# Peer query projection rebuilt as split high/low float32r matmuls, with a wider PSUM bank rotation and re-timed adaLN loads

A Trainium2 kernel in raw Bass, reviewed for correctness before it was run.

## The reference

~~~python
import math
import jax, jax.numpy as jnp
from jax import lax
import numpy as np
D_MODEL = 2048
BATCH = 1
SEQ = 256
DEPTH = 1
SB_HEADS = 8
SB_HEAD_DIM = 128
SB_WIDTH = SB_HEADS * SB_HEAD_DIM
MLA_HEADS = 8
MLA_NOPE_DIM = 128
MLA_ROPE_DIM = 64
MLA_V_DIM = 128
MLA_Q_RANK = 512
MLA_KV_RANK = 256
MLA_WIDTH = MLA_HEADS * MLA_V_DIM
MLA_QK_DIM = MLA_NOPE_DIM + MLA_ROPE_DIM
MIX_WIDTH = SB_WIDTH + MLA_WIDTH
ROPE_THETA = 10000.0
Q_BLOCK = 128
IN_PROJ_WIDTH = 3 * SB_WIDTH + MLA_Q_RANK + MLA_KV_RANK + MLA_ROPE_DIM
IN_SPLITS = [SB_WIDTH, 2 * SB_WIDTH, 3 * SB_WIDTH, 3 * SB_WIDTH + MLA_Q_RANK,
             3 * SB_WIDTH + MLA_Q_RANK + MLA_KV_RANK]
PEER_HEADS = 8
PEER_N_KEYS = 128
PEER_N_EXPERTS = PEER_N_KEYS * PEER_N_KEYS
PEER_QUERY_DIM = 256
PEER_HALF = PEER_QUERY_DIM // 2
PEER_TOPK = 16
PEER_CHUNK = 128
NORM_EPS = 1e-6
kernel_name = "hymba_sba_mla_peer_adaln_block"
def rmsnorm(x, g):
    xf = x.astype(jnp.float32)
    y = xf * lax.rsqrt(jnp.mean(xf * xf, axis=-1, keepdims=True) + NORM_EPS)
    return (y * g.astype(jnp.float32)).astype(x.dtype)
def rope_tables(positions, dtype):
    inv_freq = ROPE_THETA ** (-jnp.arange(0, MLA_ROPE_DIM, 2, dtype=jnp.float32) / MLA_ROPE_DIM)
    ang = positions.astype(jnp.float32)[..., None] * inv_freq
    return jnp.cos(ang).astype(dtype), jnp.sin(ang).astype(dtype)
def apply_rope(x, cos, sin):
    half = x.shape[-1] // 2
    x1, x2 = x[..., :half], x[..., half:]
    return jnp.concatenate([x1 * cos - x2 * sin, x2 * cos + x1 * sin], axis=-1)
def stick_breaking_attention(q, k, v):
    seq = q.shape[1]
    scale = SB_HEAD_DIM ** -0.5
    outs = []
    for blk in range(seq // Q_BLOCK):
        start = blk * Q_BLOCK
        end = start + Q_BLOCK
        z = jnp.einsum('bqhd,bkhd->bhqk', q[:, start:end], k[:, :end]).astype(jnp.float32) * scale
        t_idx = start + jnp.arange(Q_BLOCK)[:, None]
        s_idx = jnp.arange(end)[None, :]
        mask = s_idx < t_idx
        log_one_minus = jnp.where(mask, jax.nn.log_sigmoid(-z), 0.0)
        between = lax.cumsum(log_one_minus, axis=3, reverse=True) - log_one_minus
        weights = jnp.where(mask, jnp.exp(jax.nn.log_sigmoid(z) + between), 0.0)
        outs.append(jnp.einsum('bhqk,bkhd->bqhd', weights.astype(v.dtype), v[:, :end]))
    return jnp.concatenate(outs, axis=1)
def mla_attention(q_nope, q_pe, k_nope, k_pe, v):
    seq = q_nope.shape[1]
    scale = MLA_QK_DIM ** -0.5
    outs = []
    for blk in range(seq // Q_BLOCK):
        start = blk * Q_BLOCK
        end = start + Q_BLOCK
        s = (jnp.einsum('bqhd,bkhd->bhqk', q_nope[:, start:end], k_nope[:, :end])
             + jnp.einsum('bqhr,bkr->bhqk', q_pe[:, start:end], k_pe[:, :end]))
        s = s.astype(jnp.float32) * scale
        t_idx = start + jnp.arange(Q_BLOCK)[:, None]
        s_idx = jnp.arange(end)[None, :]
        s = jnp.where(s_idx <= t_idx, s, -jnp.inf)
        p = jax.nn.softmax(s, axis=-1)
        outs.append(jnp.einsum('bhqk,bkhd->bqhd', p.astype(v.dtype), v[:, :end]))
    return jnp.concatenate(outs, axis=1)
def peer_ffn(h, w_q, keys1, keys2, u_tab, v_tab):
    b, s, d = h.shape
    q = jnp.einsum('bsd,dq->bsq', h, w_q).reshape(b, s, PEER_HEADS, 2, PEER_HALF)
    s1 = jnp.einsum('bshq,hnq->bshn', q[..., 0, :], keys1)
    s2 = jnp.einsum('bshq,hnq->bshn', q[..., 1, :], keys2)
    v1, i1 = lax.top_k(s1, PEER_TOPK)
    v2, i2 = lax.top_k(s2, PEER_TOPK)
    cand = (v1[..., :, None] + v2[..., None, :]).reshape(b, s, PEER_HEADS, PEER_TOPK * PEER_TOPK)
    cand_idx = (i1[..., :, None] * PEER_N_KEYS + i2[..., None, :]).reshape(b, s, PEER_HEADS, PEER_TOPK * PEER_TOPK)
    best, pos = lax.top_k(cand, PEER_TOPK)
    expert_idx = jnp.take_along_axis(cand_idx, pos, axis=-1)
    gates = jax.nn.softmax(best.astype(jnp.float32), axis=-1).astype(h.dtype)
    n_blk = (b * s) // PEER_CHUNK
    hc = h.reshape(n_blk, PEER_CHUNK, d)
    ic = expert_idx.reshape(n_blk, PEER_CHUNK, PEER_HEADS, PEER_TOPK)
    gc = gates.reshape(n_blk, PEER_CHUNK, PEER_HEADS, PEER_TOPK)
    def block_fn(args):
        hx, ix, gx = args
        u = jnp.take(u_tab, ix, axis=0)
        act = jax.nn.gelu(jnp.einsum('chkd,cd->chk', u, hx), approximate=False)
        vv = jnp.take(v_tab, ix, axis=0)
        return jnp.einsum('chk,chkd->cd', gx * act, vv)
    y = lax.map(block_fn, (hc, ic, gc))
    return y.reshape(b, s, d)
def setup_inputs(seed: int = 0) -> dict:
    key = jax.random.key(seed)
    ks = jax.random.split(key, 24)
    f32 = jnp.float32
    D = D_MODEL
    def nrm(k, shape, scale):
        return jax.random.normal(k, shape, f32) * scale
    def gain(k, shape):
        return 1.0 + 0.02 * jax.random.normal(k, shape, f32)
    offset = jax.random.randint(ks[2], (BATCH, 1), 0, 1024, dtype=jnp.int32)
    positions = (offset + jnp.arange(SEQ, dtype=jnp.int32)[None, :]).astype(jnp.int32)
    return {
        "x": nrm(ks[0], (BATCH, SEQ, D), 1.0),
        "c": nrm(ks[1], (BATCH, D), 1.0),
        "positions": positions,
        "w_ada": nrm(ks[3], (DEPTH, D, 6 * D), D ** -0.5),
        "b_ada": nrm(ks[4], (DEPTH, 6 * D), 0.02),
        "norm1_g": gain(ks[5], (DEPTH, D)),
        "w_in": nrm(ks[6], (DEPTH, D, IN_PROJ_WIDTH), D ** -0.5),
        "mla_q_norm_g": gain(ks[7], (DEPTH, MLA_Q_RANK)),
        "w_uq": nrm(ks[8], (DEPTH, MLA_Q_RANK, MLA_HEADS * MLA_QK_DIM), MLA_Q_RANK ** -0.5),
        "mla_kv_norm_g": gain(ks[9], (DEPTH, MLA_KV_RANK)),
        "w_ukv": nrm(ks[10], (DEPTH, MLA_KV_RANK, MLA_HEADS * (MLA_NOPE_DIM + MLA_V_DIM)), MLA_KV_RANK ** -0.5),
        "out_norm_sba_g": gain(ks[11], (DEPTH, SB_WIDTH)),
        "out_norm_mla_g": gain(ks[12], (DEPTH, MLA_WIDTH)),
        "w_o": nrm(ks[13], (DEPTH, MIX_WIDTH, D), MIX_WIDTH ** -0.5),
        "norm2_g": gain(ks[14], (DEPTH, D)),
        "w_peer_q": nrm(ks[15], (DEPTH, D, PEER_HEADS * PEER_QUERY_DIM), D ** -0.5),
        "peer_keys1": nrm(ks[16], (DEPTH, PEER_HEADS, PEER_N_KEYS, PEER_HALF), PEER_HALF ** -0.5),
        "peer_keys2": nrm(ks[17], (DEPTH, PEER_HEADS, PEER_N_KEYS, PEER_HALF), PEER_HALF ** -0.5),
        "peer_u": nrm(ks[18], (DEPTH, PEER_N_EXPERTS, D), D ** -0.5),
        "peer_v": nrm(ks[19], (DEPTH, PEER_N_EXPERTS, D), PEER_HEADS ** -0.5),
        "final_norm_g": gain(ks[20], (D,)),
    }
def reference(x, c, positions, w_ada, b_ada, norm1_g, w_in, mla_q_norm_g, w_uq, mla_kv_norm_g, w_ukv,
              out_norm_sba_g, out_norm_mla_g, w_o, norm2_g, w_peer_q, peer_keys1, peer_keys2,
              peer_u, peer_v, final_norm_g):
    b, s, d = x.shape
    cos, sin = rope_tables(positions, x.dtype)
    c_act = jax.nn.silu(c)
    for l in range(DEPTH):
        mod = (c_act @ w_ada[l] + b_ada[l])[:, None, :]
        sh1, sc1, g1, sh2, sc2, g2 = jnp.split(mod, 6, axis=-1)
        h = rmsnorm(x, norm1_g[l]) * (1.0 + sc1) + sh1
        proj = h @ w_in[l]
        sq, sk, sv, cq, ckv, kr = jnp.split(proj, IN_SPLITS, axis=-1)
        sb_out = stick_breaking_attention(
            sq.reshape(b, s, SB_HEADS, SB_HEAD_DIM),
            sk.reshape(b, s, SB_HEADS, SB_HEAD_DIM),
            sv.reshape(b, s, SB_HEADS, SB_HEAD_DIM)).reshape(b, s, SB_WIDTH)
        q = (rmsnorm(cq, mla_q_norm_g[l]) @ w_uq[l]).reshape(b, s, MLA_HEADS, MLA_QK_DIM)
        q_nope = q[..., :MLA_NOPE_DIM]
        q_pe = apply_rope(q[..., MLA_NOPE_DIM:], cos[:, :, None, :], sin[:, :, None, :])
        kv = (rmsnorm(ckv, mla_kv_norm_g[l]) @ w_ukv[l]).reshape(b, s, MLA_HEADS, MLA_NOPE_DIM + MLA_V_DIM)
        k_nope = kv[..., :MLA_NOPE_DIM]
        v_mla = kv[..., MLA_NOPE_DIM:]
        k_pe = apply_rope(kr, cos, sin)
        mla_out = mla_attention(q_nope, q_pe, k_nope, k_pe, v_mla).reshape(b, s, MLA_WIDTH)
        mixed = jnp.concatenate([rmsnorm(sb_out, out_norm_sba_g[l]),
                                 rmsnorm(mla_out, out_norm_mla_g[l])], axis=-1) @ w_o[l]
        x = x + g1 * mixed
        h2 = rmsnorm(x, norm2_g[l]) * (1.0 + sc2) + sh2
        x = x + g2 * peer_ffn(h2, w_peer_q[l], peer_keys1[l], peer_keys2[l], peer_u[l], peer_v[l])
    return rmsnorm(x, final_norm_g)
_drawn_inputs = setup_inputs
def setup_inputs(seed=0):
    import zlib
    import numpy as np
    out = dict(_drawn_inputs(seed))
    spreads = {}
    factors = {'norm1_g': 3.943,
     'mla_q_norm_g': 8.0,
     'mla_kv_norm_g': 4.349,
     'out_norm_sba_g': 14.246,
     'out_norm_mla_g': 14.623,
     'norm2_g': 10.403,
     'final_norm_g': 8.47}
    for name, (base, spread) in spreads.items():
        noise = np.random.default_rng([zlib.crc32(name.encode()), seed]).standard_normal(out[name].shape)
        drawn = base * np.exp(spread * noise) if base else spread * noise
        out[name] = __import__('jax').numpy.asarray(drawn.astype(out[name].dtype))
    for name, factor in factors.items():
        out[name] = (out[name] * factor).astype(out[name].dtype)
    return out
~~~

## The kernel before

This version passed the check below.

Parts that the change does not touch are left out, as marked.

~~~python
import math
from contextlib import ExitStack
import numpy as np
import concourse.bass as bass
from concourse import mybir
ALU = mybir.AluOpType
ACT = mybir.ActivationFunctionType
AX = mybir.AxisListType
F32 = mybir.dt.float32
F32R = mybir.dt.float32r
I32 = mybir.dt.int32
U32 = mybir.dt.uint32
P = 128
D = 2048
KC = D // P
T = 256
TT = T // P
H = 8
QR, KVR, ROPE, HALF = 512, 256, 64, 32
NK = 128
TOPK = 16
SB_SCALE = 128 ** -0.5
MLA_SCALE = 192 ** -0.5
EPS = 1e-6
NEG = -1e30
NTILES = NK
QP = P // 4
KB = 1024
def build(nc, x, c, positions, w_ada, b_ada, norm1_g, w_in, mla_q_norm_g, w_uq, mla_kv_norm_g,
# ... lines 30 to 32 left out
    nc_sem = lambda name: ctx.enter_context(nc.semaphore(name))
    BASE = 16512
    A, B, C, E = BASE, BASE + 128 * KB, BASE + 172 * KB, BASE + 196 * KB
# ... lines 36 to 135 left out
    ps = nc.alloc_psum_tensor("ps", [P, 8, 512], F32)
    x2_dram = nc.dram_tensor("x2_scratch", (P, TT * D), F32, kind="Internal").ap()
    g2_dram = nc.dram_tensor("g2_scratch", (1, D), F32, kind="Internal").ap()
    filled = [nc_sem(f"bank{b}_filled") for b in range(8)]
    emptied = [nc_sem(f"bank{b}_emptied") for b in range(8)]
    unit, used = {}, [0] * 8
    def plan(names, banks):
        for k, name in enumerate(names):
            b = banks[k % len(banks)]
            unit[name] = (b, used[b])
            used[b] += 1
    def take(pe, name):
        b, o = unit[name]
        if o:
            pe.wait_ge(emptied[b], o)
        return ps[:, b, :]
    def fill(ins, name):
        ins.then_inc(filled[unit[name][0]], 1)
    def full(eng, name):
# ... lines 155 to 157 left out
    def empty(ins, name):
        ins.then_inc(emptied[unit[name][0]], 1)
    def copied(eng, name):
        b, o = unit[name]
        eng.wait_ge(emptied[b], o + 1)
    class Steps:
        def __init__(self, name):
# ... lines 165 to 169 left out
        def wait(self, eng, n=None):
            eng.wait_ge(self.sem, self.n if n is None else n)
    vec_steps, act_steps, pool_steps = Steps("vector_steps"), Steps("scalar_steps"), Steps("gpsimd_steps")
    ada_view = w_ada[0].rearrange("(kc p) n -> p kc n", p=P)
# ... lines 174 to 195 left out
    KH = KC // 2
    HALVED = 8
    ada_part_loaded = [nc_sem(f"ada_part{a}_loaded") for a in range(2)]
    ada_half_summed = nc_sem("ada_half_summed")
    def ada_load(eng, k):
        slot = item[f"ada{k}"][0]
        load(eng, f"ada{k}", (ring[slot][:, :].rearrange("p (kc n) -> p kc n", kc=KC),
                              ada_view[:, :, 512 * k:512 * k + 512]))
    def ada_load_parts(eng, k, first=False, parts=(0, 1)):
        for a in parts:
            if not first:
                eng.wait_ge(*((ada_half_summed, k - HALVED), (ada_summed, k))[a])
            eng.dma_start(ring[2][:, 4096 * a:4096 * a + 4096].rearrange("p (kc n) -> p kc n", kc=KH),
                          ada_view[:, KH * a:KH * a + KH, 512 * k:512 * k + 512]).then_inc(ada_part_loaded[a], 16)
    def ada_sum(k, acc=acc, chunks=range(KC)):
        dve = nc.vector
        a = acc[:, k % 2, :]
# ... lines 213 to 218 left out
        for kc in chunks:
            if k >= HALVED and kc % KH == 0:
                dve.wait_ge(ada_part_loaded[kc // KH], 16 * (k - HALVED + 1))
            if kc == 0:
                ins = nc.vector.tensor_scalar(a, w[:, 0, :], cact[:, 0:1], None, ALU.mult)
# ... lines 224 to 229 left out
            elif kc < KC - 1:
                vec_steps.add(ins)
                vec_steps.wait(dve)
        if kc == KC - 1:
            ins.then_inc(ada_summed, 1)
    def ada_cols(k, acc=acc):
        pe = nc.tensor
        pe.wait_ge(ada_summed, k + 1)
# ... lines 238 to 241 left out
    ada_bias = nc_sem("ada_bias_added")
    def ada_finish(part, count):
        nc.vector.wait_ge(ada_columns, 4 * (part + count))
        lo, hi = KC * part, KC * (part + count)
        nc.vector.tensor_tensor(modc[:, lo:hi], ps[:, 7, lo:hi], vcA[:, 32 + lo:32 + hi],
# ... lines 247 to 249 left out
    IN_ITEMS = [("cq", 3 * n_in, 512), ("ckv", 3 * n_in + QR, KVR + ROPE),
# ... lines 251 to 257 left out
    const_ready, vec_loaded, x_loaded, pos_loaded = map(nc_sem, ("const_ready", "vec_loaded", "x_loaded", "pos_loaded"))
    silu_exp, silu_ready, mod1_ready, row_var, row_std, row_rstd = map(
        nc_sem, ("silu_exp", "silu_ready", "mod1_ready", "row_var", "row_std", "row_rstd"))
    for k in range(8):
        plan_load(f"ada{k}", 1 + k % 2, (ada_summed, k + 1))
    plan(["vecA", "vecB"], [0, 1])
    names = [f"hT{u}" for u in range(8)]
    for name, _, _ in IN_ITEMS:
        names += [f"{name}_{i}" for i in range(2)]
    names += ["cqT0", "cqT1", "ckvT", "kpeT"] + [f"uq{u}" for u in range(4)] + ["qpe0", "qpe1"]
    names += [f"kn{u}" for u in range(4)] + [f"vm{u}" for u in range(4)] + ["qpeT0", "qpeT1"]
    plan(names, [2, 3, 4, 5, 6, 0, 1])
    for k, (name, _, _) in enumerate(IN_ITEMS):
        plan_load(name, k % 2, unit_read(f"{name}_1"))
    plan_load("w_uq", 0, unit_read("qpe1"))
    plan_load("w_ukv", 1, unit_read("vm3"))
    attention_order = []
    for k in range(2 * H + 4):
        attention_order += [f"{kind}{k - lag}" for kind, lag in (("z", 0), ("r", 2), ("o", 4)) if 0 <= k - lag < 2 * H]
    plan(attention_order, [0, 1, 2, 3, 4])
    plan([f"gb{g}" for g in range(4)] + [f"w{n}_{t}" for n in range(4) for t in range(TT)]
         + [f"h2T{u}" for u in range(8)] + [f"kT{u}" for u in range(4)] + ["p0"]
         + [f"{w}{u + (w == 'p')}" for u in range(7) for w in ("p", "sc")] + ["sc7", "g2r"], [0, 1, 2, 3, 4])
    for n in range(4):
        plan_load(f"w_o{n}", n % 2, unit_read(f"w{n}_1"))
    for n in range(4):
        plan_load(f"w_pq{n}", n % 2, unit_read(f"p{2 * n + 1}"), pieces=4)
    x_view = x[0].rearrange("(t p) d -> p t d", p=P)
    VA = [(norm1_g, 0, 16), (norm2_g, 16, 16), (b_ada, 32, 96)]
    VB = [(c, 0, 16), (mla_q_norm_g, 16, 4), (mla_kv_norm_g, 20, 2), (out_norm_sba_g, 22, 8), (out_norm_mla_g, 30, 8)]
    inv_freq = (np.float32(10000.0) ** (-np.arange(0, ROPE, 2, dtype=np.float32) / np.float32(ROPE))).astype(np.float32)
    with nc.Block() as block:
        @block.sync
        def _(sp):
            for k, vecs in enumerate((VA, VB)):
                for v, r, n in vecs:
                    sp.dma_start(vrow[r:r + n, k, :], v[0].rearrange("(r q) -> r q", q=P)).then_inc(vec_loaded, 16)
            sp.dma_start(xs[:, :, :], x_view).then_inc(x_loaded, 16)
            for k in range(8):
                ada_load(sp, k)
            name, col, width = IN_ITEMS[0]
            load_group(sp, name, win_view, col, width, KC)
        @block.gpsimd
        def _(pool):
            with nc.allow_non_contiguous_dma(reason="256 positions"):
                pool.dma_start(posi[:, :], positions[0].rearrange("(t p) -> p t", p=P)).then_inc(pos_loaded, 16)
            st_ = pool_steps
            st_.add(nc.gpsimd.memset(ident[:, :], 0.0))
# ... lines 306 to 308 left out
            st_.add(nc.gpsimd.memset(mask_mla[:, :], 0.0))
            st_.wait(pool)
            st_.add(nc.gpsimd.affine_select(out=ident[:, :], in_=ident[:, :], compare_op=ALU.not_equal, fill=1.0,
                                            base=0, pattern=[[-1, P]], channel_multiplier=1))
# ... lines 313 to 325 left out
            st_.add(nc.gpsimd.iota(iota16[:, :], [[1, TOPK]], base=0, channel_multiplier=0,
                                   allow_small_or_imprecise_dtypes=True))
            st_.wait(pool)
            nc.gpsimd.memset(kpad[:, :, :, :], 0.0).then_inc(const_ready, 1)
        @block.tensor
        def _(pe):
# ... lines 332 to 354 left out
        def _(dve):
# ... lines 356 to 360 left out
            vec_steps.add(nc.vector.tensor_scalar_add(cact[:, :], cact[:, :], 1.0))
            vec_steps.wait(dve)
            vec_steps.add(nc.vector.reciprocal(cact[:, :], cact[:, :]))
            vec_steps.wait(dve)
            vec_steps.add(nc.vector.tensor_tensor(cact[:, :], cact[:, :], vcB[:, 0:KC], ALU.mult))
            vec_steps.wait(dve)
            for k in range(8):
                ada_sum(k)
# ... lines 369 to 383 left out
    def load_wpq(eng, n):
        w = ring[item[f"w_pq{n}"][0]][:, :].rearrange("p (b n) -> p b n", b=KC)
        load(eng, f"w_pq{n}", *((w[QP * a:QP * a + QP], wpq_view[a, :, :, 512 * n:512 * n + 512]) for a in range(4)))
    def group(eng, name, width, kc):
        return loaded(eng, name)[:, 0:kc * width].rearrange("p (kc n) -> p kc n", kc=kc)
    def contract(pe, name, half, lhs, rhs, kc):
        for k in range(kc):
            ins = nc.tensor.matmul(half, lhs(k), rhs(k), start=(k == 0), stop=(k == kc - 1))
        return ins
    with nc.Block() as block:
# ... lines 394 to 399 left out
        @block.gpsimd
        def _(pool):
            for k in range(8, 16):
                ada_load_parts(pool, k, first=(k == 8))
# ... lines 404 to 552 left out
        def _(dve):
# ... lines 554 to 570 left out
            MAGIC = 1.5 * 2 ** 23
# ... lines 572 to 628 left out
    JOBS = 2 * H
# ... lines 630 to 633 left out
    SCALED, DECAY, WEIGHT = 0, 1, 2
    PROB, PROBT = 0, 1
# ... lines 636 to 639 left out
    with nc.Block() as block:
# ... lines 641 to 646 left out
        @block.gpsimd
        def _(pool):
            ada_load_parts(pool, 16)
        @block.tensor
        def _(pe):
# ... lines 652 to 663 left out
            def middle(j):
# ... lines 665 to 671 left out
                else:
                    pe.wait_ge(probs_ready, j // 2 + 1)
                    for b in range(3):
                        ins = nc.tensor.transpose(bank[:, P * b:P * b + P], ma[k][:, PROB, P * b:P * b + P], ident[:, :])
                fill(ins, f"r{j}")
            def values(j):
                h, k = j // 2, (j // 2) % 2
                if j % 2 == 0:
                    pe.wait_ge(weights_ready, h + 1)
                    w, val = za[k][:, WEIGHT, :], sbv
                else:
                    copied(pe, f"r{j}")
                    w, val = ma[k][:, PROBT, :], vm
                bank = take(pe, f"o{j}")
                nc.tensor.matmul(bank[:, 0:T], val[:, 0, P * h:P * h + P], w[:, 0:T], start=True, stop=False)
                fill(nc.tensor.matmul(bank[:, P:T], val[:, 1, P * h:P * h + P], w[:, T:T + P], start=False, stop=True),
                     f"o{j}")
            def squares(j):
                pe.wait_ge(squares_ready, j + 1)
                nc.tensor.matmul(ps[:, 6 - j % 2, 0:T], ones[:, :], sq[:, j % 2, :], start=(j < 2),
                                 stop=(j >= JOBS - 2)).then_inc(squares_summed, 1)
            for b in (5, 6):
                pe.wait_ge(emptied[b], used[b])
            for k in range(JOBS + 5):
                for stage, j in steps(k, (0, scores), (2, middle), (4, values), (5, squares)):
                    stage(j)
        @block.scalar
        def _(act):
            def scaled(j):
                if j % 2 == 0:
                    b = full(act, f"z{j}")
                    empty(nc.scalar.activation(za[(j // 2) % 2][:, SCALED, :], b[:, 0:384], ACT.Copy, scale=SB_SCALE), f"z{j}")
            def first(j):
                h, k = j // 2, (j // 2) % 2
                if j % 2 == 0:
                    w = za[k][:, WEIGHT, :]
                    act.wait_ge(neg_abs, h + 1)
                    act_steps.add(nc.scalar.activation(w, w, ACT.Exp))
                    act_steps.wait(act)
                    nc.scalar.activation(w, w, ACT.Ln, bias=1.0).then_inc(log_term, 1)
                else:
                    act.wait_ge(row_max, h + 1)
                    for i in range(TT):
# ... lines 715 to 740 left out
        def _(dve):
# ... lines 742 to 786 left out
                    for i in range(TT):
                        s = ma[k][:, PROB, P * i:P * i + P * (i + 1)]
                        ins = nc.vector.tensor_scalar(s, s, mxd[:, k, 6 + i:7 + i], None, ALU.mult)
                    ins.then_inc(probs_ready, 1)
            def masked(j):
                h, k = j // 2, (j // 2) % 2
                if j % 2 == 0:
                    w = za[k][:, WEIGHT, :]
                    dve.wait_ge(weight_exp, h + 1)
                    nc.vector.tensor_tensor(diagonals(w), diagonals(w), mask_sb[:, :].unsqueeze(1).broadcast_to([P, 2, P]),
                                            ALU.mult).then_inc(weights_ready, 1)
            for k in range(JOBS + 5):
                for stage, j in steps(k, (1, decay), (2, second), (3, masked), (0, begin)):
                    stage(j)
    grp_var, grp_std, mix_ready, x2_part, x2_squared, x2_var, x2_std, x2_rstd, xs2_act, xs2_vec = map(
        nc_sem, ("grp_var", "grp_std", "mix_ready", "x2_part", "x2_squared", "x2_var", "x2_std", "x2_rstd", "xs2_act", "xs2_vec"))
    mix_high, mix_low, w_high, w_low_vec, w_low_pool, w_high_read = map(
        nc_sem, ("mix_high", "mix_low", "weights_high", "weights_low_by_vector", "weights_low_by_gpsimd", "weights_high_read"))
    x2_stored, h2_high, a2_ready, sh2_ready, keys_loaded = map(
        nc_sem, ("x2_stored", "h2_high", "a2_ready", "sh2_ready", "keys_loaded"))
    def quarter(t, a, r):
        return t[QP * a:QP * a + QP, :].rearrange("p (q r) -> p r q", r=4)[:, r, :]
    wo_half_loaded = [nc_sem(f"w_o{n}_first_half_loaded") for n in (2, 3)]
    def load_halves(eng, n):
        name = f"w_o{n}"
        w = ring[item[name][0]][:, :].rearrange("p (kc n) -> p kc n", kc=KC)
        cols = slice(512 * n, 512 * n + 512)
        eng.wait_ge(w_high_read, KC * (n - 2) + KH + 1)
        eng.dma_start(w[:, 0:KH, :], wo_view[:, 0:KH, cols]).then_inc(wo_half_loaded[n - 2], 16)
        load(eng, name, (w[:, KH:KC, :], wo_view[:, KH:KC, cols]))
    class Chunk:
        def __init__(self, name, n, k, high):
            self.c, self.name, self.k = KC * n + k, name, k
            self.slot = item[name][0]
            self.high = high[self.c % len(high)]
            self.depth = len(high)
            self.whole = ring[self.slot][:, 512 * k:512 * k + 512]
            self.low = ring_low[self.slot][:, 512 * k:512 * k + 512]
        def make_high(self, act, made, read):
            if self.c >= 2 * KC and self.k == 0:
                act.wait_ge(wo_half_loaded[self.c // KC - 2], 16)
            elif self.k == (KH if self.c >= 2 * KC else 0):
                loaded(act, self.name)
            if self.c >= self.depth:
                act.wait_ge(read, self.c - self.depth + 1)
            nc.scalar.copy(self.high[:, :], self.whole).then_inc(made, 1)
        def low_count(self, by_vec, by_pool):
            return (by_vec, self.c // 4 + 1) if self.k % 4 == 0 else (by_pool, 3 * (self.c // 4) + self.k % 4)
        def make_low(self, eng, ops, high_made, done):
            eng.wait_ge(high_made, self.c + 1)
            ops.tensor_tensor(self.low, self.whole, self.high[:, :].bitcast(F32), ALU.subtract).then_inc(done, 1)
    def quartered(rows, t):
        return rows[:, t, :].rearrange("p (b a i) -> p a b i", a=4, i=QP)
    def in_quarters(rows, t):
        return rows[:, t, :].rearrange("p (a b i) -> p a b i", a=4, i=QP)
    def h2_evict(eng, u):
        bank = full(eng, f"h2T{u}")
        for k in range(2):
            ch = 2 * u + k
            if eng is nc.scalar:
                ins = nc.scalar.activation(h2T[:, ch, :], bank[:, T * k:T * k + T], ACT.Identity,
                                           bias=sh2q[:, ch:ch + 1], scale=a2q[:, ch:ch + 1])
            else:
# ... lines 850 to 852 left out
    with nc.Block() as block:
        @block.sync
        def _(sp):
            load_halves(sp, 2)
            for s, k in enumerate((peer_keys1, peer_keys2)):
                sp.dma_start(knat[:, s, :, :], k[0].rearrange("h n q -> n h q")).then_inc(keys_loaded, 16)
            load_halves(sp, 3)
            load_wpq(sp, 0)
            sp.wait_ge(x2_part, 8)
            sp.dma_start(x2_dram, x2[:, :, :].rearrange("p t d -> p (t d)")).then_inc(x2_stored, 16)
        @block.gpsimd
        def _(pool):
            for a in range(4):
                for r in range(4):
                    ins = nc.gpsimd.tensor_copy(quarter(sh2q, a, r), modc[QP * r:QP * r + QP, SH2 + 4 * a:SH2 + 4 * a + 4])
            ins.then_inc(sh2_ready, 1)
            pool.wait_ge(sh2_ready, 1)
            for n in range(4):
                for k in range(KC):
                    if k % 4:
                        Chunk(f"w_o{n}", n, k, wo_high).make_low(pool, nc.gpsimd, w_high, w_low_pool)
                    if k == 11 and n < 3:
                        ada_load_parts(pool, 17 + n, parts=(0,))
                    if k == 2 and n > 0:
                        ada_load_parts(pool, 16 + n, parts=(1,))
        @block.tensor
        def _(pe):
            for g in range(4):
                bank = take(pe, f"gb{g}")
                for q in range(4):
                    col = modc[:, G1 + 4 * g + q:G1 + 4 * g + q + 1]
                    ins = nc.tensor.matmul(bank[:, P * q:P * q + P], col.broadcast_to([P, P]), ident[:, :], start=True, stop=True)
                fill(ins, f"gb{g}")
            for n in range(4):
                banks = [take(pe, f"w{n}_{t}") for t in range(TT)]
                for k in range(KC):
                    w = Chunk(f"w_o{n}", n, k, wo_high)
                    if n == 0:
                        pe.wait_ge(mix_low, k + 1)
                    pe.wait_ge(*w.low_count(w_low_vec, w_low_pool))
                    for t in range(TT):
                        tokens = slice(P * t, P * t + P)
                        nc.tensor.matmul(banks[t], mix_high_part[:, k, tokens], w.high[:, :], start=(k == 0), stop=False)
                        ins = nc.tensor.matmul(banks[t], mix_low_part[:, k, tokens], w.high[:, :], start=False, stop=False)
                    ins.then_inc(w_high_read, 1)
                    for t in range(TT):
# ... lines 899 to 914 left out
        def _(act):
# ... lines 916 to 927 left out
            for n in range(4):
                for k in range(KC):
                    if n == 0:
                        act.wait_ge(mix_ready, k + 1)
                        nc.scalar.copy(mix_high_part[:, k, :], mix[:, k, :]).then_inc(mix_high, 1)
                    Chunk(f"w_o{n}", n, k, wo_high).make_high(act, w_high, w_high_read)
                    if n and k == 8:
# ... lines 935 to 947 left out
        def _(dve):
# ... lines 949 to 955 left out
            step(nc.vector.reciprocal(rs_g[:, :, :], rs_g[:, :, :]))
            def weights_low(n, k):
                Chunk(f"w_o{n}", n, k, wo_high).make_low(dve, nc.vector, w_high, w_low_vec)
            def mixed_low(h):
                dve.wait_ge(mix_high, h + 1)
                nc.vector.tensor_tensor(mix_low_part[:, h, :], mix[:, h, :], mix_high_part[:, h, :].bitcast(F32),
                                        ALU.subtract).then_inc(mix_low, 1)
            for h in range(2 * H):
                nc.vector.scalar_tensor_tensor(out=mix[:, h, :], in0=mix[:, h, :], scalar=vcB[:, 22 + h:23 + h],
# ... lines 965 to 1001 left out
            for a in range(4):
                for r in range(4):
                    o, i, cols = quarter(a2q, a, r), slice(QP * r, QP * r + QP), slice(4 * a, 4 * a + 4)
                    ins = nc.vector.scalar_tensor_tensor(out=o, in0=modc[i, SC2:SC2 + KC][:, cols], scalar=1.0,
                                                         in1=vcA[i, KC:2 * KC][:, cols], op0=ALU.add, op1=ALU.mult)
            ins.then_inc(a2_ready, 1)
            dve.wait_ge(x2_rstd, 1)
            nc.vector.tensor_scalar(quartered(xs2, 1), in_quarters(x2, 1), st[:, 3:4], None, ALU.mult).then_inc(xs2_vec, 1)
            dve.wait_ge(a2_ready, 1)
            dve.wait_ge(sh2_ready, 1)
            for u in range(0, 8, 2):
                h2_evict(nc.vector, u + 1)
    g2_stored = nc_sem("g2_stored")
    u_loaded = [nc_sem(f"u{s}_loaded") for s in range(3)]
    v_loaded = [nc_sem(f"v{s}_loaded") for s in range(3)]
    u_view = peer_u[0].rearrange("(s q j) (a c) -> j a q s c", j=NTILES, q=QP, a=4)
    UP = 64
    def load_u_tile(eng, slot, tile):
        for a in range(4):
            eng.dma_start(ubuf[slot][QP * a:QP * a + QP, :].rearrange("q (s c) -> q s c", s=4), tile(a)).then_inc(u_loaded[slot], 16)
    v_view = peer_v[0].rearrange("(p j) d -> j p d", j=NTILES)
    with nc.Block() as block:
        @block.sync
        def _(sp):
            for n in range(1, 4):
                load_wpq(sp, n)
            load_u_tile(sp, 0, lambda a: u_view[0, a])
            load_u_tile(sp, 1, lambda a: u_view[1, a])
            sp.wait_ge(ada_columns, 24)
            load_u_tile(sp, 2, lambda a: u_view[2, a])
            copied(sp, "g2r")
            sp.dma_start(g2_dram.rearrange("o (r q) -> (o r) q", q=P), g2row[:, :]).then_inc(g2_stored, 16)
            sp.wait_ge(x2_stored, 16)
        @block.gpsimd
        def _(pool):
            for k in range(20, 24):
                ada_load_parts(pool, k)
        @block.tensor
        def _(pe):
            pe.wait_ge(keys_loaded, 32)
            for u in range(4):
                bank = take(pe, f"kT{u}")
                for q in range(4):
                    ins = nc.tensor.transpose(bank[:, P * q:P * q + P], knat[:, u // 2, 4 * (u % 2) + q, :], ident[:, :])
                fill(ins, f"kT{u}")
            def query(u):
                w = group(pe, f"w_pq{u // 2}", 512, KC)
                bank = take(pe, f"p{u}")
                for s in range(2):
                    b = 2 * (u % 2) + s
                    ins = contract(pe, "", bank[:, T * s:T * s + T], lambda k: w[:, k, P * b:P * b + P],
                                   lambda k: h2T[:, k, :], KC)
                fill(ins, f"p{u}")
            def score(u):
                copied(pe, f"p{u}")
                bank = take(pe, f"sc{u}")
                for s in range(2):
                    for t in range(TT):
                        ins = nc.tensor.matmul(bank[:, P * (2 * s + t):P * (2 * s + t) + P], pq[:, u % 2, s, P * t:P * t + P],
                                               kT[:, H * s + u, :], start=True, stop=True)
                fill(ins, f"sc{u}")
            query(0)
            for u in range(4):
                copied(pe, f"kT{u}")
            for u in range(H):
                if u + 1 < H:
                    query(u + 1)
                score(u)
                if u % 2:
                    ada_cols(20 + u // 2)
            pe.wait_ge(ada_bias, 4)
            fill(nc.tensor.transpose(take(pe, "g2r")[0:KC, 0:P], modc[:, G2:G2 + KC], ident[:, :]), "g2r")
        @block.scalar
        def _(act):
            for u in range(4):
                b = full(act, f"kT{u}")
                empty(nc.scalar.copy(kT[:, 4 * u:4 * u + 4, :].rearrange("p h n -> p (h n)"), b), f"kT{u}")
            def query(u):
                b = full(act, f"p{u}")
                if u >= 2:
                    full(act, f"sc{u - 2}")
                empty(nc.scalar.copy(pq[:, u % 2, :, :].rearrange("p s t -> p (s t)"), b), f"p{u}")
            query(0)
            for u in range(8):
                nc.scalar.copy(h2s[:, 2 * u:2 * u + 2, 0, :], h2T[:, 2 * u:2 * u + 2, :]).then_inc(h2_high, 1)
            act.wait_ge(x2_stored, 16)
            for u in range(H):
                if u + 1 < H:
                    query(u + 1)
                b = full(act, f"sc{u}")
                empty(nc.scalar.copy(s_all[:, :, 2 * u:2 * u + 2, :], b.rearrange("p (s t n) -> p t s n", s=2, t=TT)), f"sc{u}")
        @block.vector
        def _(dve):
            for k in range(20, 24):
                ada_sum(k)
                for u in range(2 * (k - 20), 2 * (k - 20) + 2):
                    dve.wait_ge(h2_high, u + 1)
                    c = slice(2 * u, 2 * u + 2)
                    vec_steps.add(nc.vector.tensor_tensor(h2s[:, c, 1, :], h2T[:, c, :], h2s[:, c, 0, :].bitcast(F32), ALU.subtract))
            ada_finish(5, 1)
            b = full(dve, "g2r")
            empty(nc.vector.tensor_copy(g2row[:, :], b[0:KC, 0:P]), "g2r")
    transposed, high_ready, multiplied, hid_ready = map(nc_sem, ("u_transposed", "u_high_ready", "u_multiplied", "hid_ready"))
    vec_low_ready, pool_low_ready = nc_sem("u_low_ready_by_vector"), nc_sem("u_low_ready_by_gpsimd")
    best_shifted, best_exp, gate_ready = map(nc_sem, ("best_shifted", "best_exp", "gate_ready"))
    FIRST, TURN, TOPK_TURNS, LAST = 2, 3, 2 * TT * H, 3
    TURNS = (NTILES - FIRST - LAST) // TURN
    assert FIRST + TURN * TURNS + LAST == NTILES
    POOL_LOW = (0, 1, 3)
    VEC_LOW = tuple(g for g in range(4) if g not in POOL_LOW)
    class Tile:
        def __init__(self, base, turn=0):
            self.base, self.turn = base, turn
            self.n = base + TURN * turn
            self.slot = base % 3
        def group(self, g):
            return 4 * self.n + g
        def early(self, n):
            return isinstance(self.n, int) and self.n < n
        def low_ready(self, g):
            sem, mine = (pool_low_ready, POOL_LOW) if g in POOL_LOW else (vec_low_ready, VEC_LOW)
            return sem, len(mine) * self.n + mine.index(g) + 1
    def low(eng, tile, g):
        eng.wait_ge(high_ready, tile.group(g) + 1)
        (nc.gpsimd if g in POOL_LOW else nc.vector).tensor_tensor(
            ulo[g][:, :], uT[g][:, :], uhi[g][:, :].bitcast(F32), ALU.subtract).then_inc(tile.low_ready(g)[0], 1)
    with nc.Block() as block:
        @block.sync
# ... lines 1130 to 1165 left out
        @block.gpsimd
        def _(pool):
            def body(tile):
                for g in POOL_LOW:
# ... lines 1170 to 1178 left out
        def _(act):
            def high(tile, g):
                act.wait_ge(transposed, tile.group(g) + 1)
                nc.scalar.copy(uhi[g][:, :], uT[g][:, :]).then_inc(high_ready, 1)
            def gelu(tile):
                act.wait_ge(multiplied, 4 * tile.n + 4)
                nc.scalar.activation(hid[:, bass.ds(tile.n, 1), :].rearrange("p o t -> p (o t)"),
                                     ps[:, 3 + tile.slot, 0:T], ACT.Gelu).then_inc(hid_ready, 1)
            def body(tile, first=False):
                for g in range(4):
                    high(tile, g)
# ... lines 1190 to 1207 left out
        def _(dve):
# ... lines 1209 to 1212 left out
            def transpose(tile, g):
                if g == 0:
                    dve.wait_ge(u_loaded[tile.slot], UP * (tile.base // 3 + 1 + tile.turn))
                if not tile.early(1):
                    dve.wait_ge(multiplied, tile.group(g) - 3)
                rows = ubuf[tile.slot][:, :].rearrange("p (s b i) -> p b s i", s=4, i=QP)[:, 4 * g:4 * g + 4]
                nc.vector.transpose(uT[g][:, :].rearrange("p (b s i) -> p b s i", b=4, s=4), rows).then_inc(transposed, 1)
            def fence():
                nc.vector.drain()
            def top16(part, side, src, again):
                first, second = ((tk_v[:, side, k:k + 8], tk_i[:, side, k:k + 8]) for k in (0, 8))
                if part == 0:
# ... lines 1225 to 1259 left out
            def topk_select(i):
# ... lines 1261 to 1263 left out
                fence()
            def topk(part, i):
                if part == 0:
                    topk_load(i)
# ... lines 1268 to 1280 left out
                elif part == 21:
                    topk_select(i)
            def body(tile, turn=None, part=0, last=False):
                for g in range(4):
                    if g in VEC_LOW:
# ... lines 1286 to 1300 left out
            nc.vector.tensor_tensor(best[:, :, :], best[:, :, :], gsum[:, 0, :].unsqueeze(2).broadcast_to([P, TT * H, TOPK]),
                                    ALU.subtract).then_inc(best_shifted, 1)
            dve.wait_ge(best_exp, 1)
            step(nc.vector.reduce_sum(gsum[:, 0, :], best[:, :, :], AX.X))
# ... lines 1305 to 1316 left out
    GT = 4
    MINE = GT - 1
    with nc.Block() as block:
        @block.tensor
        def _(pe):
# ... lines 1322 to 1325 left out
            ins.then_inc(slots_turned, 1)
            def gates(group, k, again):
                pe.wait_ge(rows_ready, group + 1)
                pe.wait_ge(columns_ready, group + 1)
                pe.wait_ge(fourth_ready, group + 1)
                if again:
                    pe.wait_ge(gated, group - 1)
                for q in range(GT):
                    ins = nc.tensor.matmul(ps[:, 3 + k, P * q:P * q + P], oneh1[:, k, q, :], oneh2[:, k, q, :],
# ... lines 1335 to 1341 left out
        @block.gpsimd
        def _(pool):
            pool.wait_ge(slots_ready, 3)
            def fourth(group, k, again):
                if again:
                    pool.wait_ge(gates_made, group - 1)
                nc.gpsimd.tensor_copy(slot[:, k, :].unsqueeze(2), selT[:, :, bass.ds(GT * group + MINE, 1)])\
                    .then_inc(slot_copied, 1)
                pool.wait_ge(slot_copied, group + 1)
                pool.sem_inc(slot_seen, 1)
                if k == 0:
# ... lines 1353 to 1362 left out
        def _(act):
            act.wait_ge(slots_ready, 3)
            nc.scalar.activation(negT[:, :], selT[:, 1, :], ACT.Copy, scale=-1.0).then_inc(columns_negated, 1)
            act.wait_ge(columns_negated, 1)
            def columns(group, k, again):
                if again:
                    act.wait_ge(gates_made, group - 1)
                for q in range(MINE):
                    ins = nc.scalar.activation(oneh2[:, k, q, :], iota[:, :], ACT.Abs, bias=negT[:, bass.ds(GT * group + q, 1)])
                ins.then_inc(distance_ready, 1)
                act.wait_ge(distance_ready, group + 1)
                nc.scalar.activation(oneh2[:, k, 0:MINE, :], oneh2[:, k, 0:MINE, :], ACT.Relu, bias=1.0, scale=-1.0)\
                    .then_inc(columns_ready, 1)
# ... lines 1376 to 1381 left out
        def _(dve):
# ... lines 1383 to 1385 left out
            dve.wait_ge(slots_ready, 3)
            def rows(group, k):
                for q in range(MINE + k):
                    t = GT * group + q
                    ins = nc.vector.tensor_scalar(oneh1[:, k, q, :], iota[:, :], selT[:, 0, bass.ds(t, 1)],
                                                  selT[:, 2, bass.ds(t, 1)], ALU.is_equal, ALU.mult)
                ins.then_inc(rows_ready, 1)
            def gating(group, k):
                dve.wait_ge(gates_made, group + 1)
                h = hid[:, :, bass.ds(GT * group, GT)].rearrange("p j t -> p t j")
                nc.vector.tensor_tensor(h, h, ps[:, 3 + k, :].rearrange("p (t j) -> p t j", t=GT), ALU.mult).then_inc(gated, 1)
# ... lines 1397 to 1407 left out
    VTURN, VFIRST = 6, 2
# ... lines 1409 to 1420 left out
    with nc.Block() as block:
# ... lines 1422 to 1458 left out
        def _(act):
            def body(d):
                act.wait_ge(v_loaded[d.slot], 16 * (d.base // 3 + 1 + 2 * d.turn))
                if not d.early(2):
                    act.wait_ge(down, d.n - 1)
                nc.scalar.copy(vhi[:, d.buf, :], ubuf[d.slot][:, :]).then_inc(v_high, 1)
                nc.scalar.copy(asp[:, d.hbuf, 0, :], hid[:, bass.ds(d.n, 1), :].rearrange("p o t -> p (o t)")).then_inc(h_high, 1)
            down_tiles(act, body)
            for m in range(8):
# ... lines 1468 to 1477 left out
        def _(dve):
# ... lines 1479 to 1482 left out
            def body(d):
                dve.wait_ge(h_high, d.n + 1)
                nc.vector.tensor_tensor(asp[:, d.hbuf, 1, :], hid[:, bass.ds(d.n, 1), :].rearrange("p o t -> p (o t)"),
                                        asp[:, d.hbuf, 0, :].bitcast(F32), ALU.subtract).then_inc(h_low, 1)
                dve.wait_ge(v_high, d.n + 1)
                nc.vector.tensor_tensor(vlo[:, d.buf, :], ubuf[d.slot][:, :], vhi[:, d.buf, :].bitcast(F32), ALU.subtract)\
# ... lines 1489 to 1509 left out
_INS = ["x", "c", "positions", "w_ada", "b_ada", "norm1_g", "w_in", "mla_q_norm_g", "w_uq", "mla_kv_norm_g", "w_ukv",
        "out_norm_sba_g", "out_norm_mla_g", "w_o", "norm2_g", "w_peer_q", "peer_keys1", "peer_keys2", "peer_u",
        "peer_v", "final_norm_g"]
def kernel(**inputs):
# ... lines 1514 to 1517 left out
    for name in _INS:
        a = np.ascontiguousarray(inputs[name])
        arrays[f"in_{name}"] = a
        args.append(nc.dram_tensor(f"in_{name}", a.shape, mybir.dt.from_np(a.dtype), kind="ExternalInput").ap())
    args.append(nc.dram_tensor("out_0", (1, T, D), F32, kind="ExternalOutput").ap())
# ... lines 1523 to 1526 left out
~~~

## The change

The peer query projection stops using plain float32 matmuls and takes the scheme already used for w_o. Each weight chunk is rounded to a float32r high part by the scalar engine, its residue is formed in place by vector and gpsimd, and three partial products accumulate in PSUM. All four query column blocks of a weight group advance together, chunk by chunk, so that conversion, residues, matmuls, scores and the last adaLN columns overlap. The retrieval phase rotates over seven PSUM banks instead of five, and the adaLN loads move earlier and are threaded through the residue loop.

~~~diff
--- before.py
+++ after.py
@@ -275,10 +275,12 @@
     for k in range(2 * H + 4):
         attention_order += [f"{kind}{k - lag}" for kind, lag in (("z", 0), ("r", 2), ("o", 4)) if 0 <= k - lag < 2 * H]
     plan(attention_order, [0, 1, 2, 3, 4])
     plan([f"gb{g}" for g in range(4)] + [f"w{n}_{t}" for n in range(4) for t in range(TT)]
-         + [f"h2T{u}" for u in range(8)] + [f"kT{u}" for u in range(4)] + ["p0"]
-         + [f"{w}{u + (w == 'p')}" for u in range(7) for w in ("p", "sc")] + ["sc7", "g2r"], [0, 1, 2, 3, 4])
+         + [f"h2T{u}" for u in range(8)], [0, 1, 2, 3, 4])
+    before_retrieval = list(used)
+    plan([f"kT{u}" for u in range(4)] + ["p0", "p1", "p2", "p3", "sc0", "sc1", "p4", "p5", "sc2", "sc3", "p6", "p7",
+                                         "sc4", "sc5", "sc6", "sc7", "g2r"], [0, 1, 2, 3, 4, 5, 6])
     for n in range(4):
         plan_load(f"w_o{n}", n % 2, unit_read(f"w{n}_1"))
     for n in range(4):
         plan_load(f"w_pq{n}", n % 2, unit_read(f"p{2 * n + 1}"), pieces=4)
@@ -690,9 +692,9 @@
                 pe.wait_ge(squares_ready, j + 1)
                 nc.tensor.matmul(ps[:, 6 - j % 2, 0:T], ones[:, :], sq[:, j % 2, :], start=(j < 2),
                                  stop=(j >= JOBS - 2)).then_inc(squares_summed, 1)
             for b in (5, 6):
-                pe.wait_ge(emptied[b], used[b])
+                pe.wait_ge(emptied[b], before_retrieval[b])
             for k in range(JOBS + 5):
                 for stage, j in steps(k, (0, scores), (2, middle), (4, values), (5, squares)):
                     stage(j)
         @block.scalar
@@ -801,8 +803,9 @@
     grp_var, grp_std, mix_ready, x2_part, x2_squared, x2_var, x2_std, x2_rstd, xs2_act, xs2_vec = map(
         nc_sem, ("grp_var", "grp_std", "mix_ready", "x2_part", "x2_squared", "x2_var", "x2_std", "x2_rstd", "xs2_act", "xs2_vec"))
     mix_high, mix_low, w_high, w_low_vec, w_low_pool, w_high_read = map(
         nc_sem, ("mix_high", "mix_low", "weights_high", "weights_low_by_vector", "weights_low_by_gpsimd", "weights_high_read"))
+    h2_low = nc_sem("h2_low")
     x2_stored, h2_high, a2_ready, sh2_ready, keys_loaded = map(
         nc_sem, ("x2_stored", "h2_high", "a2_ready", "sh2_ready", "keys_loaded"))
     def quarter(t, a, r):
         return t[QP * a:QP * a + QP, :].rearrange("p (q r) -> p r q", r=4)[:, r, :]
@@ -813,8 +816,10 @@
         cols = slice(512 * n, 512 * n + 512)
         eng.wait_ge(w_high_read, KC * (n - 2) + KH + 1)
         eng.dma_start(w[:, 0:KH, :], wo_view[:, 0:KH, cols]).then_inc(wo_half_loaded[n - 2], 16)
         load(eng, name, (w[:, KH:KC, :], wo_view[:, KH:KC, cols]))
+    def name_is_halved(name):
+        return name in ("w_o2", "w_o3")
     class Chunk:
         def __init__(self, name, n, k, high):
             self.c, self.name, self.k = KC * n + k, name, k
             self.slot = item[name][0]
@@ -822,11 +827,12 @@
             self.depth = len(high)
             self.whole = ring[self.slot][:, 512 * k:512 * k + 512]
             self.low = ring_low[self.slot][:, 512 * k:512 * k + 512]
         def make_high(self, act, made, read):
-            if self.c >= 2 * KC and self.k == 0:
+            halved = name_is_halved(self.name)
+            if halved and self.k == 0:
                 act.wait_ge(wo_half_loaded[self.c // KC - 2], 16)
-            elif self.k == (KH if self.c >= 2 * KC else 0):
+            elif self.k == (KH if halved else 0):
                 loaded(act, self.name)
             if self.c >= self.depth:
                 act.wait_ge(read, self.c - self.depth + 1)
             nc.scalar.copy(self.high[:, :], self.whole).then_inc(made, 1)
@@ -870,12 +876,13 @@
             for n in range(4):
                 for k in range(KC):
                     if k % 4:
                         Chunk(f"w_o{n}", n, k, wo_high).make_low(pool, nc.gpsimd, w_high, w_low_pool)
-                    if k == 11 and n < 3:
+                    if k == 11:
                         ada_load_parts(pool, 17 + n, parts=(0,))
                     if k == 2 and n > 0:
                         ada_load_parts(pool, 16 + n, parts=(1,))
+            ada_load_parts(pool, 20, parts=(1,))
         @block.tensor
         def _(pe):
             for g in range(4):
                 bank = take(pe, f"gb{g}")
@@ -1019,57 +1026,78 @@
     def load_u_tile(eng, slot, tile):
         for a in range(4):
             eng.dma_start(ubuf[slot][QP * a:QP * a + QP, :].rearrange("q (s c) -> q s c", s=4), tile(a)).then_inc(u_loaded[slot], 16)
     v_view = peer_v[0].rearrange("(p j) d -> j p d", j=NTILES)
+    q_high, q_low_vec, q_low_pool, q_high_read = map(
+        nc_sem, ("query_weights_high", "query_weights_low_by_vector", "query_weights_low_by_gpsimd", "query_weights_high_read"))
+    wq_high = [at(f"wq_high{b}", C + (16 + 2 * b) * KB, [P, 512], F32R) for b in range(2)] + uhi[2:4]
     with nc.Block() as block:
         @block.sync
         def _(sp):
             for n in range(1, 4):
                 load_wpq(sp, n)
             load_u_tile(sp, 0, lambda a: u_view[0, a])
             load_u_tile(sp, 1, lambda a: u_view[1, a])
+            full(sp, "p7")
             sp.wait_ge(ada_columns, 24)
             load_u_tile(sp, 2, lambda a: u_view[2, a])
             copied(sp, "g2r")
             sp.dma_start(g2_dram.rearrange("o (r q) -> (o r) q", q=P), g2row[:, :]).then_inc(g2_stored, 16)
             sp.wait_ge(x2_stored, 16)
         @block.gpsimd
         def _(pool):
-            for k in range(20, 24):
-                ada_load_parts(pool, k)
+            for n in range(4):
+                for k in range(KC):
+                    if k % 4:
+                        Chunk(f"w_pq{n}", n, k, wq_high).make_low(pool, nc.gpsimd, q_high, q_low_pool)
+                    if k == 11 and n < 3:
+                        ada_load_parts(pool, 21 + n, parts=(0,))
+                    if k == 2 and n > 0:
+                        ada_load_parts(pool, 20 + n, parts=(1,))
         @block.tensor
         def _(pe):
             pe.wait_ge(keys_loaded, 32)
             for u in range(4):
                 bank = take(pe, f"kT{u}")
                 for q in range(4):
                     ins = nc.tensor.transpose(bank[:, P * q:P * q + P], knat[:, u // 2, 4 * (u % 2) + q, :], ident[:, :])
                 fill(ins, f"kT{u}")
-            def query(u):
-                w = group(pe, f"w_pq{u // 2}", 512, KC)
-                bank = take(pe, f"p{u}")
-                for s in range(2):
-                    b = 2 * (u % 2) + s
-                    ins = contract(pe, "", bank[:, T * s:T * s + T], lambda k: w[:, k, P * b:P * b + P],
-                                   lambda k: h2T[:, k, :], KC)
-                fill(ins, f"p{u}")
+            for u in range(4):
+                copied(pe, f"kT{u}")
             def score(u):
                 copied(pe, f"p{u}")
                 bank = take(pe, f"sc{u}")
                 for s in range(2):
                     for t in range(TT):
                         ins = nc.tensor.matmul(bank[:, P * (2 * s + t):P * (2 * s + t) + P], pq[:, u % 2, s, P * t:P * t + P],
                                                kT[:, H * s + u, :], start=True, stop=True)
                 fill(ins, f"sc{u}")
-            query(0)
-            for u in range(4):
-                copied(pe, f"kT{u}")
-            for u in range(H):
-                if u + 1 < H:
-                    query(u + 1)
-                score(u)
-                if u % 2:
-                    ada_cols(20 + u // 2)
+            for n in range(4):
+                banks = [take(pe, f"p{2 * n + i}") for i in range(2)]
+                for k in range(KC):
+                    w = Chunk(f"w_pq{n}", n, k, wq_high)
+                    if n == 0:
+                        pe.wait_ge(h2_low, k // 2 + 1)
+                    pe.wait_ge(*w.low_count(q_low_vec, q_low_pool))
+                    halves_of = [banks[b // 2][:, T * (b % 2):T * (b % 2) + T] for b in range(4)]
+                    for b in range(4):
+                        for part in range(2):
+                            ins = nc.tensor.matmul(halves_of[b], w.high[:, P * b:P * b + P], h2s[:, k, part, :],
+                                                   start=(k == 0 and part == 0), stop=False, skip_group_check=True)
+                    ins.then_inc(q_high_read, 1)
+                    for b in range(4):
+                        ins = nc.tensor.matmul(halves_of[b], w.low[:, P * b:P * b + P], h2s[:, k, 0, :],
+                                               start=False, stop=(k == KC - 1), skip_group_check=True)
+                        if k == KC - 1 and b % 2:
+                            fill(ins, f"p{2 * n + b // 2}")
+                    if n and k == 5:
+                        score(2 * n - 2)
+                    if n and k == 7:
+                        score(2 * n - 1)
+                        ada_cols(19 + n)
+            score(6)
+            score(7)
+            ada_cols(23)
             pe.wait_ge(ada_bias, 4)
             fill(nc.tensor.transpose(take(pe, "g2r")[0:KC, 0:P], modc[:, G2:G2 + KC], ident[:, :]), "g2r")
         @block.scalar
         def _(act):
@@ -1080,25 +1108,43 @@
                 b = full(act, f"p{u}")
                 if u >= 2:
                     full(act, f"sc{u - 2}")
                 empty(nc.scalar.copy(pq[:, u % 2, :, :].rearrange("p s t -> p (s t)"), b), f"p{u}")
-            query(0)
-            for u in range(8):
-                nc.scalar.copy(h2s[:, 2 * u:2 * u + 2, 0, :], h2T[:, 2 * u:2 * u + 2, :]).then_inc(h2_high, 1)
-            act.wait_ge(x2_stored, 16)
-            for u in range(H):
-                if u + 1 < H:
-                    query(u + 1)
+            def scores_out(u):
                 b = full(act, f"sc{u}")
                 empty(nc.scalar.copy(s_all[:, :, 2 * u:2 * u + 2, :], b.rearrange("p (s t n) -> p t s n", s=2, t=TT)), f"sc{u}")
+            for n in range(4):
+                for k in range(KC):
+                    if n == 0 and k % 2 == 0:
+                        nc.scalar.copy(h2s[:, k:k + 2, 0, :], h2T[:, k:k + 2, :]).then_inc(h2_high, 1)
+                    Chunk(f"w_pq{n}", n, k, wq_high).make_high(act, q_high, q_high_read)
+                    if n and k in (3, 5):
+                        query(2 * n - 2 + (k == 5))
+                    if n and k in (11, 13):
+                        if n == 1 and k == 11:
+                            act.wait_ge(x2_stored, 16)
+                        scores_out(2 * n - 2 + (k == 13))
+            query(6)
+            query(7)
+            scores_out(6)
+            scores_out(7)
         @block.vector
         def _(dve):
-            for k in range(20, 24):
-                ada_sum(k)
-                for u in range(2 * (k - 20), 2 * (k - 20) + 2):
-                    dve.wait_ge(h2_high, u + 1)
-                    c = slice(2 * u, 2 * u + 2)
-                    vec_steps.add(nc.vector.tensor_tensor(h2s[:, c, 1, :], h2T[:, c, :], h2s[:, c, 0, :].bitcast(F32), ALU.subtract))
+            def weights_low(n, k):
+                Chunk(f"w_pq{n}", n, k, wq_high).make_low(dve, nc.vector, q_high, q_low_vec)
+            for u in range(8):
+                dve.wait_ge(h2_high, u + 1)
+                c = slice(2 * u, 2 * u + 2)
+                nc.vector.tensor_tensor(h2s[:, c, 1, :], h2T[:, c, :], h2s[:, c, 0, :].bitcast(F32), ALU.subtract).then_inc(h2_low, 1)
+                if u % 2 == 0:
+                    weights_low(0, 2 * u)
+            for n in range(4):
+                for q in range(4):
+                    if n and q < 3:
+                        weights_low(n, 4 * q + 4)
+                    if q == 3 and n < 3:
+                        weights_low(n + 1, 0)
+                    ada_sum(20 + n, chunks=range(4 * q, 4 * q + 4))
             ada_finish(5, 1)
             b = full(dve, "g2r")
             empty(nc.vector.tensor_copy(g2row[:, :], b[0:KC, 0:P]), "g2r")
     transposed, high_ready, multiplied, hid_ready = map(nc_sem, ("u_transposed", "u_high_ready", "u_multiplied", "hid_ready"))
~~~

## The check

The check is the build for the chip, then a run in the instruction-level simulator with its race detector on. The run must end, and the outputs must be finite and agree with the reference within bounds. The ways it can end:

A. it passes
B. a data race: two accesses to the same memory (SBUF, PSUM or DRAM) that nothing orders, a PSUM bank conflict among them
C. a semaphore race: a wait that different increments can meet, or an increment or clear that is not ordered with a wait and can change what the wait sees
D. deadlock or hang: instructions wait on each other for ever, whether the build finds the cycle, the simulator stops, or the run times out
E. NaN or inf turns up in an output or on the way
F. wrong values: finite, but they differ from the reference by more than the check allows
G. a read of memory that was never written or still holds another tile's data, or an access out of bounds
H. the build refuses the kernel: no space, an operand or instruction that the hardware rules do not allow, or a check of the builder such as low-precision accumulation
I. the chip stops the program with an error

## The review, before the run

**PSUM accumulation (least trusted).** For each n, `banks` holds two banks, and `halves_of[b] = banks[b // 2][:, T*(b%2) : ...]` puts two 256-column groups in each. The old `contract` finished one half before starting the other. The new loop keeps both open through all 16 chunks. Every group opens with `start=(k == 0 and part == 0)`.

The Trainium skill's "PSUM — Partial Sum Buffer" page says a starting matmul clears the written-bits of the whole 2 KiB bank in the quadrants it touches. It does not clear only its own columns. Here is the first bank at k=0:

- b=0, part 0, start: bits cleared, columns 0:256 written. Part 1 adds.
- b=1, part 0, start: bits of all 512 columns cleared, columns 256:512 written. Part 1 adds.
- b=0 low, start=False: the bits of 0:256 are clear, so `w.low·h2_high` overwrites the sum.
- b=1 low: its bits are set, so it adds.

Chunk 0 therefore keeps only its tiny residue product in columns 0:256. The second bank does the same to b=2. `b % 2` is the key side, so the first-side query of all eight heads loses 128 of 2048 contraction terms. That is roughly a quarter of the query's magnitude in relative error. `s1`, the top-16 choice and the gates then change, and different experts are fetched. All values stay finite. `skip_group_check=True` turns off the check meant for overlapping groups. Only the first matmul issued in each bank should start.

**Bank rotation.** kT0–3 use banks 0–3; p0, p1, p2, p3 use 4, 5, 6, 0; sc0, sc1 use 1, 2; p4, p5 use 3, 4; sc2, sc3 use 5, 6; p6, p7 use 0, 1; sc4–sc7 use 2–5; g2r uses 6. In every bank the takes follow plan order. Banks 5 and 6 hold the uncounted squares, but the w_o matmuls already depend on their statistics. `before_retrieval` keeps the attention wait from counting future uses.

**High buffers.** Depth is 4. `make_high` waits `q_high_read >= c-3`, and PE raises it only after waiting for the residue, so the vector and gpsimd reads are covered too. `full(sp, "p7")` precedes the u tile 2 load, which fits `wq_high` overlapping that buffer. The allocation lines are hidden, so some aliasing risk remains.

**Residue counts.** Vector makes c=0,4,…,60 in order, 16 in all. Gpsimd makes three per four chunks. Both match `low_count`. The in-place write follows the ACT read through `q_high`.

**Ring reuse.** w_pq2 waits for p1 and w_pq3 for p3. Each is filled by the last low matmul of its slot.

**h2s.** ACT raises `h2_high`, vector raises `h2_low`, and PE waits `k // 2 + 1`. ACT reaches h2T chunks 14–15 only after PE has taken p0 and read ten chunks.

**pq and s_all.** `query(u)` waits for sc{u-2}; `score(u)` waits for p{u} to be copied. `x2_stored` is awaited before the first s_all write.

**adaLN loads.** Part 0 of 20 is loaded at n=3, k=11 of w_o, and part 1 at the end of that block. Retrieval loads 21–23 once per part. Each load waits for the sum that frees its half.

**Deadlock.** Gpsimd stops at c=11 for the first half of sum 20. Vector's last prior need is `h2_high >= 8`, which needs chunk 9 read, and that residue is already made. Gpsimd's wait at c=18 needs sum 20 complete; vector first needs high(16), hence chunk 12 read, whose residue vector made itself. PE's `ada_cols(20)` at n=1, k=7 then has its sum. Later groups repeat this pattern.

**Operands.** Stationary is [128,128], moving is [128,256], float32r on both sides. Chunk columns match the ring layout.

Chances: A 8, B 5, C 1, D 3, E 1, F 76, G 2, H 3, I 1.
Forecast: F.

## The result

The version gave wrong values.

~~~text
output 0 (1, 256, 2048): relative error 2.758e-01 (under 2e-2 is asked for); farthest at (0, 222, 1628): 4.532747268676758 for -37.081790924072266
~~~

## The repair

A later version passed the same check. Against the failing version:

~~~diff
--- before.py
+++ after.py
@@ -1076,19 +1076,19 @@
                 for k in range(KC):
                     w = Chunk(f"w_pq{n}", n, k, wq_high)
                     if n == 0:
                         pe.wait_ge(h2_low, k // 2 + 1)
                     pe.wait_ge(*w.low_count(q_low_vec, q_low_pool))
                     halves_of = [banks[b // 2][:, T * (b % 2):T * (b % 2) + T] for b in range(4)]
                     for b in range(4):
                         for part in range(2):
                             ins = nc.tensor.matmul(halves_of[b], w.high[:, P * b:P * b + P], h2s[:, k, part, :],
-                                                   start=(k == 0 and part == 0), stop=False, skip_group_check=True)
+                                                   start=(k == 0 and part == 0 and b % 2 == 0), stop=False, skip_group_check=True)
                     ins.then_inc(q_high_read, 1)
                     for b in range(4):
                         ins = nc.tensor.matmul(halves_of[b], w.low[:, P * b:P * b + P], h2s[:, k, 0, :],
                                                start=False, stop=(k == KC - 1), skip_group_check=True)
                         if k == KC - 1 and b % 2:
                             fill(ins, f"p{2 * n + b // 2}")
                     if n and k == 5:
                         score(2 * n - 2)
                     if n and k == 7:
~~~

## Why

**The fault.** The new PE loop in the retrieval block opens two accumulation groups in one PSUM bank and gives each its own start:

`halves_of = [banks[b // 2][:, T * (b % 2):T * (b % 2) + T] for b in range(4)]`

`start=(k == 0 and part == 0), stop=False, skip_group_check=True`

With T = 256, b = 0 and b = 1 are columns 0:256 and 256:512 of one 2 KiB bank. Values b = 2 and b = 3 split the second bank in the same way. The start condition does not depend on b, so at k = 0 each bank receives two starts.

The Trainium skill's page "PSUM — Partial Sum Buffer" says a start clears the written-bits of the whole bank in the quadrants written. It leaves the data alone. Each output here has 128 partitions, so all four quadrants are hit. For the first bank at k = 0:

1. b = 0, part 0 starts: all bits are cleared and columns 0:256 are written. Part 1 adds.
2. b = 1, part 0 starts: all bits are cleared again, those of 0:256 included. Columns 256:512 are written. Part 1 adds.
3. The residue matmul for b = 0 (`w.low`, `start=False`) finds the bits of 0:256 clear. It overwrites the sum instead of adding.
4. The residue matmul for b = 1 finds its bits set and adds.

From k = 1 onward every bit is set and all matmuls add. The even halves therefore lack `w.high` times both parts of h2 for chunk 0. They keep only that chunk's small residue product, and lose in effect 128 of the 2048 contraction terms.

In `score`, `b % 2` is the key side s. The damage therefore falls on the first-side query of all eight heads, which is scored against `peer_keys1`. If the terms have similar size and independent signs, the lost sixteenth of them is about a quarter of the query's norm. Scores on that side change, and with them the top-16 choice, the gates and the experts selected can change. The result stays finite, as in the message: relative error 2.758e-01 against 2e-2.

The earlier `query` used the same two halves and was safe. Its `contract` finished all chunks of one half before the other half started, so the cleared bits belonged to a completed sum.

**The repair.** One condition changes: `start=(k == 0 and part == 0 and b % 2 == 0)`. The b = 0 start clears the bank, old users' bits included. The first matmul of b = 1 then finds its columns' bits clear and overwrites whatever data lay there. That sets its own bits and leaves those of b = 0 set. All later matmuls add. The two groups use disjoint columns, as this idiom requires.

This cures the arithmetic. The comparison with the reference is unchanged, and `skip_group_check=True` stays as it was. Every printed line of the repair other than the start condition is context. The seven-bank rotation, the residue semaphores and the moved adaLN loads were left untouched and pass with it.

**Not settled.** No intermediate queries or scores are shown, so the step from the damaged query to 2.758e-01, or to the position (0, 222, 1628), was not traced. How many experts changed is not known.

## On a chip

Yes, it would do harm: the skill's PSUM page reports, as measured on trn2, that a second start in the same bank and quadrant makes the first group's next matmul overwrite its partial sum, with no error raised. A chip would silently return wrong values; this version itself was not run on one.

## The review in hindsight

The forecast and the cause were both right. The deciding step was to write out the matmuls of b = 0 and b = 1 at k = 0 against the first bank, and to ask what the second start does to columns that another group still needs: "b=1, part 0, start: bits of all 512 columns cleared". The comparison with the old `contract`, which closed one half before opening the other, showed why the same layout used to be safe. The remedy given, "Only the first matmul issued in each bank should start", is what the repair does.

Two smaller statements went beyond what is shown. The review says that `skip_group_check=True` "turns off the check meant for overlapping groups"; the argument's name suggests this, but no printed line says what is skipped, and the repair keeps the argument. The estimate of "roughly a quarter of the query's magnitude" rests on the contraction terms having similar size and independent signs, which was not stated.

## What to carry to other kernels

When a loop is turned round so that several accumulations advance together, count the starts per PSUM bank and quadrant, not per output slice. On trn2 a start clears the written-bits of the whole 2 KiB bank in the quadrants it writes, so a slice still open beside it in those quadrants loses its partial sum at its next matmul. Where open groups share a bank and quadrant, check that the start sits on the first matmul issued there and on no later one, and that the groups use disjoint columns, so that the others first overwrite through their cleared bits. A layout that was safe when one group finished before the next began is not safe once they are interleaved and each still gives its own start.
